# A change to a kernel

A Trainium2 kernel in raw Bass. Each change is traced through the code before it is run; then its result is given, and at the end why.

## The inputs

From the reference program:

~~~python
D_MODEL = 1024
BATCH = 1
SEQ = 512
DEPTH = 2
HEAD_DIM = 64
EPS = 1e-6
LRU_WIDTH = D_MODEL // 2
LRU_BLOCKS = 8
LRU_BLOCK = LRU_WIDTH // LRU_BLOCKS
LRU_CONV = 4
LRU_C = 8.0
SB_HEADS = 8
SB_WIDTH = SB_HEADS * HEAD_DIM
Q_BLOCK = 128
N_EVEN_SPLITS = 5
SWA_HEADS = D_MODEL // HEAD_DIM
SWA_KV_HEADS = 4
SWA_GROUP = SWA_HEADS // SWA_KV_HEADS
WINDOW = 128
D_FF = 2816
FFN_CONV = 3
N_EVEN = (DEPTH + 1) // 2
N_ODD = DEPTH // 2
N_MIXERS = 2
N_A = (DEPTH + 1) // 2
N_B = DEPTH // 2
N_SUB = 3
FFN_RES = 0.5
MLA_HEADS = 16
Q_LORA = 384
KV_LORA = 256
QK_NOPE = 64
QK_ROPE = 32
V_HEAD = 64
ROPE_THETA = 10000.0
DIL_GROUPS = ((128, 1), (512, 4), (2048, 16))
N_GROUPS = 3
DIL_HEADS = 16
DIL_HEAD_DIM = 64
DIL_BLOCK = 128
DIL_WIDTH = DIL_HEADS * DIL_HEAD_DIM
N_BUCKETS = 32
MAX_DISTANCE = 2048
_drawn_inputs = setup_inputs
def setup_inputs(seed=0):
    out = dict(first_inputs(seed))
    for name, value in second_inputs(seed + 1).items():
        if name != "x":
            out[name + "_2"] = value
    return out
def setup_inputs(seed=0):
    import zlib
    import numpy as np
    out = dict(_drawn_inputs(seed))
    spreads = {}
    factors = {'norm_mix_g': 8.0,
     'norm_ffn_g': 6.512,
     'ev_conv_b': 3.673,
     'ev_ba': 8.0,
     'ev_bx': 8.0,
     'ev_qn_g': 8.0,
     'ev_kn_g': 8.0,
     'od_qn_g': 8.0,
     'od_kn_g': 8.0,
     'od_sinks': 60.288,
     'ffn_conv_b': 8.0,
     'mla_q_norm_2': 64.0,
     'mla_kv_norm_2': 26.176,
     'norm_pre_2': 8.0,
     'norm_post_2': 8.0,
     'b_mod_2': 8.0,
     'ffn_w_gate_2': 3.416,
     'ffn_w_up_2': 3.176,
     'ffn_w_down_2': 3.186,
     'mla_w_in_2': 3.182,
     'mla_w_q_up_2': 3.504,
     'mla_w_kv_up_2': 3.199,
     'mla_w_o_2': 3.22,
     'dil_w_in_2': 3.238,
     'dil_w_o_2': 3.248,
     'rel_bias_2': 36.19}
    for name, (base, spread) in spreads.items():
        noise = np.random.default_rng([zlib.crc32(name.encode()), seed]).standard_normal(out[name].shape)
        drawn = base * np.exp(spread * noise) if base else spread * noise
        out[name] = __import__('jax').numpy.asarray(drawn.astype(out[name].dtype))
    for name, factor in factors.items():
        out[name] = (out[name] * factor).astype(out[name].dtype)
    return out
~~~

## The kernel

This version passes the check below. Parts that the changes do not touch are left out, as marked.

~~~python
import math
from contextlib import ExitStack
import numpy as np
import concourse.bass as bass
from concourse import mybir
F32 = mybir.dt.float32
F32R = mybir.dt.float32r
ACT = mybir.ActivationFunctionType
ALU = mybir.AluOpType
AX = mybir.AxisListType
EPS = 1e-6
NEG = -float(2.0 ** 100)
S = 512
P = 128
# ... lines 15 to 30 left out
    for half in (0, 1):
        at = 11 * half
# ... lines 33 to 65 left out
    at, out = 0, {}
# ... lines 67 to 75 left out
def const_arrays():
    i = np.arange(P)
    c = {}
# ... lines 79 to 86 stand in the diff
    c["adiag"] = (i[:, None] // 32 == np.arange(4)[None, :]) * 1.0
    half = 16
    freqs = np.float32(10000.0) ** (-np.arange(half, dtype=np.float32) / np.float32(half))
    ang = (np.arange(S, dtype=np.float32)[:, None] * freqs[None, :].astype(np.float32)).astype(np.float64)
    cos, sin = np.cos(ang).T, np.sin(ang).T
    trig = np.zeros((P, S))
    trig[64:80], trig[80:96] = cos, cos
# ... lines 94 to 100 stand in the diff
    large = 16 + (np.log(d / np.float32(16)) / np.float32(math.log(2048 / 16)) * np.float32(16)).astype(np.int32)
    return np.where(dist < 16, dist, np.minimum(large, 31))
# ... lines 103 to 110 left out
    return np.ascontiguousarray(np.concatenate([o0, o1, o2], axis=1))
class Signal:
    def __init__(self, handle, step=1):
        self.handle, self.step, self.n, self.at = handle, step, 0, {}
    def up(self, *names):
        self.n += self.step
        for name in names:
            self.at[name] = self.n
        return self.handle, self.step
# ... lines 120 to 128 left out
    def wait_ge(self, signal, name):
        value = signal.at.get(name, 0) if self.counting else signal.at[name]
        if self.passed.get(signal, 0) < value:
            self.passed[signal] = value
            self.e.wait_ge(signal.handle, value)
# ... lines 134 to 136 left out
class Ring:
    def __init__(self, *banks):
        self.banks, self.at = banks, 0
    def next(self):
        self.at += 1
        return self.banks[(self.at - 1) % len(self.banks)]
def program(nc, xt, wst, mst, crow, vec, cst, trig, oh, tab, wax, out, bvec, lse):
    with ExitStack() as ctx:
        sem = lambda n: ctx.enter_context(nc.semaphore(n))
        base, limit = 16512, 229368
        pos = [base]
        ctx.enter_context(nc.sbuf_tensor("arena", [P, (limit - base) // 4 - 16], F32))
        def at(name, offset, shape, dt=F32):
            n = 4
            for s in shape[1:]:
                n *= s
            assert offset + n <= limit, (name, offset + n, limit)
            return nc.alloc_sbuf_tensor_at(name, shape, dt, offset=offset)
        def sb(name, shape, dt=F32):
            n = 4
            for s in shape[1:]:
                n *= s
            t = at(name, pos[0], shape, dt)
            pos[0] += (n + 31) // 32 * 32
            return t
# ... lines 162 to 164 left out
        hh_off = pos[0]
        HH = sb("HH", [P, 8, S], F32R)
        hl_off = pos[0]
        HL = sb("HL", [P, 8, S], F32R)
        ph = (pos[0] + 127) // 128 * 128
        pos[0] = ph + 79872
# ... lines 171 to 174 left out
        whi = sb("whi", [P, SPLIT, BT * 128], F32R)
        mraw = sb("mraw", [P, 2, 1024])
# ... lines 177 to 188 stand in the diff
        SQ = sb("SQ", [P, S])
        RS = sb("RS", [P, 2, S])
        TT = sb("TT", [P, 4, S])
        small = sb("small", [P, 160])
        ps = ctx.enter_context(nc.psum_tensor("ps", [P, 8, 512], F32))
# ... lines 194 to 196 left out
        T = [TT[:, i, :] for i in range(4)] + [TX[:]]
# ... lines 198 to 207 left out
        Q = at("Q", ph + 16384, [P, 4, S])
        K = at("K", ph + 24576, [P, 4, S])
        VV = at("VV", ph + 32768, [P, 4, S])
        XC = at("XC", ph + 40960, [P, 4, S])
        RR = at("RR", ph + 49152, [P, 4, S])
        GI = at("GI", ph + 57344, [P, 4, S])
# ... lines 214 to 222 stand in the diff
        V2 = at("V2", ph + 20480, [P, 4, 256])
        PP = [at("PP%d" % i, ph + 24576 + 4096 * i, [P, 4, 256]) for i in range(3)]
# ... lines 225 to 241 left out
        QK = [at("QK%d" % i, ph + 16384 + 12288 * i, [P, 6, S]) for i in range(2)]
# ... lines 243 to 251 left out
        def col(name, i=0, w=1):
            a = cols[name][0] + i
            return V[:, a:a + w]
# ... lines 255 to 266 left out
        mm_done = Signal(sem("mm_done"))
# ... lines 268 to 271 left out
        a_mix = Signal(sem("a_mix"))
        v_mod = Signal(sem("v_mod"))
        v_norm = Signal(sem("v_norm"))
        v_ffn = Signal(sem("v_ffn"))
        v_mix = Signal(sem("v_mix"))
        g_done = Signal(sem("g_done"))
# ... lines 278 to 280 left out
        c_in = {n: Signal(sem("c_in_" + n), 16) for n, _ in CONST_WIDTHS}
# ... lines 282 to 287 left out
        signals = [mm_done, whi_made, wlo_made, a_norm, a_ffn, a_mix, v_mod, v_norm, v_ffn, v_mix, g_done]
        signals += w_in + m_in + m0_in + list(c_in.values()) + bb_in
# ... lines 290 to 303 stand in the diff
        stage_starts += range(240, 271)
        free_blocks = [b for b in range(20, nblocks) if b not in stage_starts]
# ... lines 306 to 311 left out
        def tensor_engine(lane):
            e = lane.e
            owner, main = {}, [Ring(4, 5, 6, 7)]
            def take(key, banks):
                bank = banks.next()
                for signal, name in freed.get(owner.get(bank), ()):
                    lane.wait_ge(signal, name)
                owner[bank], bank_of[key] = key, bank
                return ps[:, bank, :]
# ... lines 321 to 327 left out
            def proj(keys, nk, sh, sl, ready, between=None, ks=None):
                o = {}
                for k in ks or range(nk):
                    for key in keys:
                        wh, wl, names = weights(1)
                        o[key] = take(key, main[0]) if k == 0 else ps[:, bank_of[key], :]
                        lane.wait_ge(*ready(k))
                        e.matmul(o[key], wh, sh(k), start=k == 0, stop=False)
                        e.matmul(o[key], wh, sl(k), start=False, stop=False)
                        ins = e.matmul(o[key], wl, sh(k), start=False, stop=k == nk - 1)
                        if k == nk - 1:
                            names = names + [key]
                        if names:
                            ins.then_inc(*mm_done.up(*names))
                    if between is not None:
                        between(k)
# ... lines 344 to 360 left out
            hh, hl = (lambda k: HH[:, k, :]), (lambda k: HL[:, k, :])
# ... lines 362 to 364 left out
            def sums(o, src, rhs, at_, first=False):
                for j in range(4):
                    ins = e.matmul(o[:, 4 * j + at_:4 * j + at_ + rhs.shape[1]], src[:, 128 * j:128 * j + 128], rhs,
                                   start=first and j == 0, stop=j == 3, skip_group_check=True)
                return ins
# ... lines 370 to 377 left out
            def norm_total(s, idle=8):
                o, one = take(("tot", s), sum_bank), C["ones"][:, 0:1]
# ... lines 380 to 390 left out
            def post_norm(layer, sub, last=False):
                s, one = ("q", layer, sub), C["ones"][:, 0:1]
# ... lines 393 to 414 left out
            def qk_norm(stage, i, m, banks):
                o = take(("qkn", stage, m), banks)
                lane.wait_ge(c_in["blk"], "in")
                lane.wait_ge(a_mix, ("qks", stage, m))
                e.matmul(o, C["blk"][:], T[i % 2], start=True, stop=True).then_inc(*mm_done.up(("qkn", stage, m)))
            def ffn(tag, s):
                main[0] = Ring(*range(8))
                ph_, pl_ = PH[tag], PL[tag]
                for half in (0, 1):
# ... lines 424 to 429 left out
                    for m in range(8):
                        proj([("d", tag, half, m)], 11, lambda k: ph_[:, k, :], lambda k: pl_[:, k, :],
                             lambda k: (v_ffn, ("pl", tag, 11 * half + k)))
            def out_proj(stage, sh, sl, ready):
# ... lines 434 to 440 stand in the diff
                    o = take(key, banks)
                    lane.wait_ge(wax_in, "wax")
                    e.matmul(o, WAX[:, w, :], XC[:, m, :], start=True, stop=True).then_inc(*mm_done.up(key))
            def even():
                first, second = Ring(0, 1, 2, 3), Ring(4, 5, 6, 7)
                ready = normed(("f", 0, 0))
                main[0] = first
                proj([("xr", 0), ("gr", 0), ("xr", 1), ("gr", 1)], 8, hh, hl, ready)
                main[0] = second
                proj([("xr", 2), ("gr", 2), ("xr", 3), ("gr", 3)], 8, hh, hl, ready,
                     lambda k: lru_gates(k - 4, first) if k in (4, 5) else None)
# ... lines 452 to 502 stand in the diff
                proj([("qk", "od", m) for m in range(4)], 8, hh, hl, ready)
                def heads_norm(m):
                    at_ = dict(zip((2, 5) if len(od_norms[m]) > 1 else (3,), od_norms[m]))
# ... lines 506 to 509 left out
            def swa():
                sb_, tb_, ob = Ring(0, 1, 2, 3), Ring(4, 5, 6), Ring(7)
# ... lines 512 to 532 left out
                def heads_out(s):
                    n, g = s // 4, s % 4
                    half, c0 = 64 * (g % 2), 0 if n else 1
                    if g % 2 == 0:
                        take(("swo", n, g // 2), ob)
                    o = ps[:, bank_of[("swo", n, g // 2)], :]
                    for c in range(c0, 2):
                        lane.wait_ge(*((a_mix, ("px", s, 0)) if c == 0 else (v_mix, ("px", s, 1))))
                        lane.wait_ge(a_mix, ("v2", n - 1 + c))
                        ins = e.matmul(o[half:half + 64, :], V2[:, n - 1 + c, 64 * g:64 * g + 64], PTS[s % 3][:, c, :],
                                       start=c == c0, stop=c == 1)
                    ins.then_inc(*mm_done.up(("swo", s)))
                def bias():
# ... lines 546 to 561 left out
            def mla():
# ... lines 563 to 599 left out
                def heads_out(s):
                    h, n = s // 4, s % 4
                    half = 64 * (h % 2)
                    if n == 0 and h % 2 == 0:
                        take(("mo", h // 2), ob)
                    o = ps[:, bank_of[("mo", h // 2)], :]
                    lane.wait_ge(a_mix if n % 2 else v_mix, ("mx", s))
                    lane.wait_ge(a_mix, ("vm", h // 8, 3))
                    for c in range(n + 1):
                        ins = e.matmul(o[half:half + 64, n * 128:(n + 1) * 128], VM[:, c, 64 * h:64 * h + 64],
                                       PTM[s % 3][:, 128 * c:128 * c + 128], start=c == 0, stop=c == n)
                    ins.then_inc(*mm_done.up(("mo", s)))
# ... lines 612 to 622 left out
            def dilated():
                ready = normed(("p", 1, 1))
# ... lines 625 to 635 left out
                def logits(c, hh_):
                    qk, hs = QK[c % 2], slice(64 * hh_, 64 * hh_ + 64)
# ... lines 638 to 670 left out
                def values(c, hh_):
# ... lines 672 to 674 left out
                    blk = 0
# ... lines 676 to 683 left out
                    for r in range(4):
                        lane.wait_ge(a_mix, ("pd", c, hh_, blk // 4))
                        e.matmul(tok_view(oh_, 1, r), vn[:, 4 + r, fs], PD[:, 128 * blk:128 * blk + 128], start=False, stop=False,
                                 skip_group_check=True)
# ... lines 688 to 742 left out
                main[0] = ob
                out_part((7,), range(8))
# ... lines 745 to 751 stand in the diff
            first_norm(0, 1)
            ffn("f0", ("f", 0, 1))
            first_norm(1, 0)
            odd()
            lane.wait_ge(c_in["ident"], "in")
# ... lines 757 to 774 left out
        def scalar_engine(lane):
            e = lane.e
            def bank(key):
                return ps[:, bank_of[key], :]
# ... lines 779 to 894 left out
            def out_proj(stage, s, before, residual):
                for m in range(8):
# ... lines 897 to 904 left out
                    e.activation(Y[stage][:, m, :], bank(key), ACT.Copy).then_inc(*a_norm.up(("y", s, m)))
# ... lines 906 to 910 left out
            def qk_square(stage, i, m, prev):
                key = ("qk", stage, m)
                lane.wait_ge(mm_done, key)
                if i >= 2:
                    lane.wait_ge(v_mix, ("qk", stage, prev))
                e.activation(T[i % 2], bank(key), ACT.Square).then_inc(*a_mix.up(("qks", stage, m)))
            def qk_rsqrt(stage, i, m):
                y = RS[:, i % 2, :]
                lane.wait_ge(mm_done, ("qkn", stage, m))
                e.activation(y, bank(("qkn", stage, m)), ACT.Ln, bias=EPSC[:, 0:1], scale=1.0 / 64).then_inc(
                    *a_mix.up(("qkl", stage, m)))
# ... lines 922 to 928 stand in the diff
                    *a_mix.up(("xc0", m)))
                lane.wait_ge(mm_done, ("gr", m))
# ... lines 931 to 933 left out
                e.activation(z, bank(("gr", m)), ACT.Square).then_inc(*a_mix.up(("g0", m)))
                lane.wait_ge(v_mix, ("g1", m))
                e.activation(z, z, ACT.Tanh, scale=math.sqrt(2.0 / math.pi)).then_inc(*a_mix.up(("g2", m)))
            def lru_gates(m):
                lane.wait_ge(mm_done, ("lr", m))
                e.activation(RR[:, m, :], bank(("lr", m)), ACT.Sigmoid, bias=col("ba", m)).then_inc(*a_mix.up(("rr", m)))
                freed[("lr", m)] = ((a_mix, ("rr", m)),)
                lane.wait_ge(mm_done, ("li", m))
                if m >= 2:
                    lane.wait_ge(v_mix, ("gi", m - 2))
                e.activation(T[2 + m % 2], bank(("li", m)), ACT.Sigmoid, bias=col("bx", m)).then_inc(*a_mix.up(("ri", m)))
# ... lines 945 to 956 left out
            def lru_root(m):
                lane.wait_ge(v_mix, ("d", m))
                e.activation(XC[:, m, :], XC[:, m, :], ACT.Exp, scale=0.5).then_inc(*a_mix.up(("sqr", m)))
            def lru_high(m):
                lane.wait_ge(v_mix, ("ya", m))
                e.activation(YH[:, m, :], T[4], ACT.Copy).then_inc(*a_mix.up(("yh", m)))
            def even():
# ... lines 964 to 973 left out
                lru_gates(2)
                lru_gates(3)
# ... lines 976 to 981 stand in the diff
                for q in range(4):
                    lane.wait_ge(mm_done, ("vv", q))
                    e.activation(VV[:, q, :], bank(("vv", q)), ACT.Copy).then_inc(*a_mix.up(("vv", q)))
                    freed[("vv", q)] = ((a_mix, ("vv", q)),)
                for i, m in enumerate(ev_order):
                    feed(8)
                    if i - 1 in lru_steps:
# ... lines 989 to 1031 stand in the diff
                    for i in od_norms[m]:
                        qk_square("od", i, i, i - 2)
# ... lines 1034 to 1036 left out
                for q in range(4):
                    lane.wait_ge(mm_done, ("v2", q))
                    e.activation(V2[:, q, :], bank(("v2", q))[:, 0:256], ACT.Copy).then_inc(*a_mix.up(("v2", q)))
                    freed[("v2", q)] = ((a_mix, ("v2", q)),)
            def swa():
                def front(s):
                    c0, s_, pp = 0 if s >= 4 else 1, smr[s % 4], PP[s % 3]
                    lane.wait_ge(v_mix, ("neg", s))
                    for j in range(4):
                        p = pp[:, j, 128 * c0:256]
                        e.activation(p, p, ACT.Exp, bias=s_[:, j:j + 1], accum_out=s_[:, 12 + j:13 + j]).then_inc(
# ... lines 1048 to 1056 left out
                def keep(s):
                    n, g = s // 4, s % 4
                    if g % 2:
                        a_ = 4 * (g // 2)
                        src = bank(("swo", n, g // 2)).rearrange("p (j q) -> p j q", j=4)
                        lane.wait_ge(mm_done, ("swo", s))
                        e.activation(HH[:, a_:a_ + 4, n * 128:(n + 1) * 128], src, ACT.Copy).then_inc(
                            *a_mix.up(("swh", n, g // 2)))
                def bias():
# ... lines 1066 to 1078 left out
            def mla():
# ... lines 1080 to 1134 left out
                def keep(s):
                    if s % 8 == 7:
                        m = s // 8
                        lane.wait_ge(mm_done, ("mo", s))
                        e.activation(HH[:, m, :], bank(("mo", m)), ACT.Copy).then_inc(*a_mix.up(("mh", m)))
# ... lines 1140 to 1150 left out
            def dilated():
# ... lines 1152 to 1192 left out
                def keep(m):
                    lane.wait_ge(v_mix, ("yf", m))
                    lane.wait_ge(mm_done, ("dl", 7, 8))
                    e.activation(HH[:, m, :], YF[:, m, :], ACT.Copy).then_inc(*a_mix.up(("dh", m)))
# ... lines 1197 to 1217 left out
            def first_gain(m):
                lane.wait_ge(v_mod, "amb")
                lane.wait_ge(v_mod, ("step", m))
                e.activation(AM[:, 0, m:m + 1], MOD[:, 1, m:m + 1], ACT.Identity, bias=small[:, 8 + m:9 + m],
                             scale=gain_of("mix_g", 0)[:, m:m + 1]).then_inc(*a_norm.up(("am0", m)))
# ... lines 1223 to 1280 left out
        def vector_engine(lane):
            e = lane.e
            def bank(key):
                return ps[:, bank_of[key], :]
            def mod_step(n):
                v, j = divmod(n, 8)
                raw = MR0[:, n, :] if n < 16 else mraw[:, n % 2, :]
                lane.wait_ge(mod_load(n), n)
                lane.wait_ge(a_norm, "c" if v < 12 else "c2")
                e.tensor_tensor_reduce(out=raw, in0=raw, in1=CB[:], scale=1.0, scalar=0.0, op0=ALU.mult, op1=ALU.add,
                                       accum_out=MOD[:, v, j:j + 1]).then_inc(*v_mod.up(("step", n)))
                if j == 7 and v >= 2:
                    bias = col("ada_b", 8 * v, 8) if v < 12 else col("b_mod", 8 * (v - 12), 8)
                    lane.wait_ge(v_mod, ("step", n))
                    e.tensor_tensor(MOD[:, v, :], MOD[:, v, :], bias, ALU.add).then_inc(*v_mod.up(("mod", v)))
# ... lines 1296 to 1315 left out
                e.tensor_scalar(h, total, -0.5 / 1024, -0.5 * EPS, ALU.mult, ALU.add).then_inc(*v_norm.up(("half", s)))
# ... lines 1317 to 1327 left out
                    ins = e.tensor_scalar(dst[:, 128 * j:128 * j + 128], C["ident"][:], tok[k + 3][:, j:j + 1], None, ALU.mult)
# ... lines 1329 to 1341 left out
            def modulate(s, v, idx, after=None, update=None):
                R = bank(("root", s))
                def low(m):
# ... lines 1345 to 1404 left out
            def post_norm(layer, sub, stage, last=False):
# ... lines 1406 to 1434 left out
                def update(m):
                    e.scalar_tensor_tensor(y[:, m, :], y[:, m, :], GM[:, idx, m:m + 1], bank(("root", s)), ALU.mult,
                                           ALU.mult).then_inc(*v_norm.up(("yn", s, m)))
                    lane.wait_ge(v_norm, ("yn", s, m))
                    e.tensor_tensor(X[:, m, :], X[:, m, :], y[:, m, :], ALU.add).then_inc(*v_norm.up(("x", s, m)))
# ... lines 1440 to 1506 left out
            def out_proj(stage, s, gate=None):
                if gate is None:
                    gains(s)
                for m in range(8):
# ... lines 1511 to 1514 left out
                    if gate is not None:
                        residual(key, gate, m, ("x", s, m))
                    else:
# ... lines 1518 to 1543 stand in the diff
            def lru_conv(m):
                x, xc = bank(("xr", m)), XC[:, m, :]
                lane.wait_ge(a_mix, ("xc0", m))
                for s_, j in ((1, 2), (2, 1), (3, 0)):
                    if s_ > 1:
                        lane.wait_ge(v_mix, ("xc%d" % (s_ - 1), m))
                    e.scalar_tensor_tensor(xc[:, s_:S], x[:, 0:S - s_], col("cw", 4 * j + m), xc[:, s_:S], ALU.mult,
                                           ALU.add).then_inc(*v_mix.up(("xc%d" % s_, m), ("xc", m)))
# ... lines 1552 to 1554 left out
                e.tensor_scalar(z, z, 0.044715, 1.0, ALU.mult, ALU.add).then_inc(*v_mix.up(("g0", m)))
# ... lines 1556 to 1558 left out
                e.scalar_tensor_tensor(GE[:, m, :], z, 1.0, g, ALU.add, ALU.mult).then_inc(*v_mix.up(("ge", m)))
# ... lines 1560 to 1562 left out
                e.tensor_tensor(GI[:, m, :], T[2 + m % 2], XC[:, m, :], ALU.mult).then_inc(*v_mix.up(("gi", m)))
# ... lines 1564 to 1580 left out
            def even():
# ... lines 1582 to 1594 left out
                for i in range(8):
                    feed(8)
                    if i - 1 in lru_steps:
                        lru_low(lru_steps.index(i - 1))
                    if i in lru_steps:
# ... lines 1600 to 1651 stand in the diff
                    c0, s_ = 0 if n else 1, smr[s % 4]
                    b = bank_of[("sc", s, 0)]
                    sc = ps[:, b:b + 2, :].rearrange("p a (h k) -> p (a h) k", h=2)
# ... lines 1655 to 1672 left out
                def scale(s):
# ... lines 1674 to 1688 left out
                def keep(s):
                    n, g = s // 4, s % 4
                    if g % 2:
                        a_, key = 4 * (g // 2), ("swo", n, g // 2)
                        src = bank(key).rearrange("p (j q) -> p j q", j=4)
                        sl = slice(n * 128, (n + 1) * 128)
                        keep_low(HL[:, a_:a_ + 4, sl], src, HH[:, a_:a_ + 4, sl], a_mix, ("swh", n, g // 2), ("swl", n, g // 2))
                        freed[key] = ((v_mix, ("swl", n, g // 2)),)
# ... lines 1697 to 1705 left out
            def mla():
# ... lines 1707 to 1710 left out
                        e.tensor_copy(CL[:, m, :], bank(("lat", m))).then_inc(*v_mix.up(("cl0", m)))
# ... lines 1712 to 1775 left out
                def keep(s):
                    if s % 8 == 7:
                        m = s // 8
                        keep_low(HL[:, m, :], bank(("mo", m)), HH[:, m, :], a_mix, ("mh", m), ("ml", m))
                        freed[("mo", m)] = ((v_mix, ("ml", m)),)
# ... lines 1781 to 1793 left out
            def dilated():
# ... lines 1795 to 1875 left out
                    e.tensor_tensor(YF[:, c, :], T[0], bank(("od", c)), ALU.mult).then_inc(*v_mix.up(("yf", c)))
                    freed[("od", c)] = ((v_mix, ("yf", c)),)
                def keep(m):
                    keep_low(HL[:, m, :], YF[:, m, :], HH[:, m, :], a_mix, ("dh", m), ("dy", m))
# ... lines 1880 to 1941 left out
            for m in range(8):
# ... lines 1943 to 1951 left out
                lane.wait_ge(a_norm, ("hh", s, m))
                e.scalar_tensor_tensor(HL[:, m, :], T[m % 5], MOD[:, 0, m:m + 1], HH[:, m, :].bitcast(F32), ALU.add,
                                       ALU.subtract).then_inc(*v_norm.up(("hl", s, m)))
# ... lines 1955 to 1958 left out
            e.tensor_scalar(small[:, 4:8], col("lam", 0, 4), -1.0, 0.0, ALU.mult, ALU.max).then_inc(*v_mod.up("lam0"))
            lane.wait_ge(v_mod, "lam0")
            lane.wait_ge(a_norm, "lam2")
# ... lines 1962 to 1971 stand in the diff
            ffn("f0", 0, ("f", 1, 0), gate=5)
            first_norm(1, 0)
            odd()
            lane.wait_ge(mm_done, ("v2", 3))
            lane.wait_ge(c_in["band"], "in")
# ... lines 1977 to 1983 left out
            lane.wait_ge(c_in["caus"], "in")
# ... lines 1985 to 1995 left out
            post_norm(1, 2, "b1", last=True)
        def gpsimd_engine(lane):
# ... lines 1998 to 2021 stand in the diff
            e.tensor_tensor(KRP[64:96, :], KRP[64:96, :], T[0][64:96, :], ALU.add).then_inc(*g_done.up("krp"))
            lane.wait_ge(g_done, "krp")
            def turn(h):
                q = QH[h % 3][64:96, :]
                lane.wait_ge(v_mix, (("rope", h), 1))
                e.tensor_tensor(q, q, T[1 + h % 2][64:96, :], ALU.add).then_inc(*g_done.up(("rope", h)))
            def spread_rope(h):
                if h >= 3:
                    lane.wait_ge(mm_done, ("ms", 4 * (h - 3) + 3))
                e.tensor_copy(KH[h % 3][64:96, :], KRP[64:96, :]).then_inc(*g_done.up(("kr", h)))
# ... lines 2032 to 2203 left out
def matrices(a):
    m = {}
    ev = a["ev_w_in"][0]
    m["ev_in"] = ev
    m["ev_out"] = a["ev_w_out"][0]
    od = a["od_w_in"][0]
# ... lines 2210 to 2216 left out
        for half in range(2):
# ... lines 2218 to 2316 left out
~~~

## The check

Each version is built for the chip and then run in the instruction-level simulator with its race detector on. The run must end, and the outputs must be finite and agree with the reference within bounds. A version can fail by a data race, a semaphore race, a deadlock, NaN or inf, wrong values, a read of memory that it has not written, or a refusal by the build. The simulator fills memory that was never written with NaN and refuses most reads of bytes that still belong to an earlier tile.

## Change 1, to the kernel above

~~~diff
--- before.py
+++ after.py
@@ -79,8 +79,9 @@
     c["ident"] = np.eye(P)
     c["ones"] = np.ones((P, P))
     c["blk"] = (i[:, None] // 64 == i[None, :] // 64) * 1.0
-    c["later"] = (i[:, None] > i[None, :]) * 1.0
-    c["tri"] = (i[:, None] < i[None, :]) * 1.0
+    c["nlater"] = (i[:, None] >= i[None, :]) * -1.0
+    c["nones"] = -np.ones((P, P))
+    c["tneg"] = np.where(i[:, None] >= i[None, :], NEG, 0.0)
     c["caus"] = np.concatenate([np.zeros((P, 384)), np.where(i[None, :] <= i[:, None], 0.0, NEG)], axis=1)
     j = np.arange(256)
     c["band"] = np.where((j[None, :] > i[:, None]) & (j[None, :] <= i[:, None] + 128), 0.0, NEG)
@@ -94,7 +95,7 @@
     trig[96:112], trig[112:128] = -sin, sin
     c["trig"] = trig
     return {k: v.astype(np.float32) for k, v in c.items()}
-CONST_WIDTHS = [("ident", 128), ("ones", 128), ("blk", 128), ("later", 128), ("tri", 128), ("caus", 512),
+CONST_WIDTHS = [("ident", 128), ("nlater", 128), ("nones", 128), ("tneg", 128), ("ones", 128), ("blk", 128), ("caus", 512),
                 ("band", 256), ("adiag", 4)]
 def bucket(dist):
     d = np.maximum(dist, 1).astype(np.float32)
@@ -177,12 +178,14 @@
         cb_off = pos[0]
         CB = sb("CB", [P, 1024])
         V = sb("V", [P, ncols])
+        cr_off = pos[0]
+        CR = {n: at("r_" + n, cr_off + 512 * i, [P, 128], F32R) for i, n in enumerate(("ident", "nlater", "nones", "tneg"))}
         C = {n: sb("c_" + n, [P, w]) for n, w in CONST_WIDTHS}
         MOD = sb("MOD", [P, 30, 8])
         AM = sb("AM", [P, 10, 8])
         GM = sb("GM", [P, 6, 8])
         CF = sb("CF", [P, 4])
-        QS = sb("QS", [P, 2])
+        QS = sb("QS", [P, 4])
         EPSC = sb("EPSC", [P, 1])
         GV = sb("GV", [P, 2])
         NR = sb("NR", [P, 40])
@@ -214,9 +217,10 @@
         GE = at("GE", ph + 65536, [P, 4, S])
         WAX = at("WAX", ph + 73728, [P, 8, 128])
         LN = [at("LN%d" % i, ph + 73728 + 2048 * i, [P, S]) for i in range(2)]
-        SPB = [at("SPB%d" % i, ph + 40960 + 10240 * i, [P, 1280]) for i in range(3)]
-        SNB = [at("SNB%d" % i, ph + 40960 + 10240 * i + 5120, [P, 1280]) for i in range(3)]
-        SNB += [at("SNB3", hh_off, [P, 1280]), at("SNB4", hl_off, [P, 1280])]
+        SPB = [at("SPB%d" % i, ph + 40960 + 5120 * i, [P, 1280]) for i in range(3)]
+        SPL = [at("SPL%d" % i, ph + 40960 + 5120 * i, [P, 1280], F32R) for i in range(3)]
+        SPH = [at("SPH%d" % i, ph + 56320 + 5120 * i, [P, 1280], F32R) for i in range(3)]
+        SNB = [at("SNB%d" % i, o, [P, 1280]) for i, o in enumerate((ph + 71680, hh_off, hl_off))]
         off, wid = [0, 512, 896, 1152], [512, 384, 256, 128]
         Q2 = at("Q2", ph, [P, 8, S])
         K2 = at("K2", ph + 16384, [P, 2, S])
@@ -290,14 +294,16 @@
         signals += x_in + [vec_in, cb_in, wax_in, oh_in, tab_in, trig_in, fv_out, x_out]
         signals += [max_out, max_in, top_out, top_in, sum_out, sum_in, inv_out, inv_in]
         bank_of, freed = {}, {}
-        st_slot = (0, 2, 4, 1, 3)
+        st_slot = (2, 3, 4, 2) + (0, 1, 3, 4, 2) * 6
         ev_order = (0, 4, 1, 5, 2, 6, 3, 7)
-        lru_steps = (1, 2, 4, 5)
+        lru_steps = (1, 2, 3, 4)
         od_norms = {4: (0, 1), 5: (2, 3), 6: (4, 5), 7: (6,), 8: (7,), 9: (8,), 10: (9,)}
         lat_sets = ((3, 4), (0, 1, 2))
         lat_order = lat_sets[0] + lat_sets[1]
         sd_at = [0, 128, 384, 640] + [896 + 128 * r for r in range(4)] + [1408 + 32 * r for r in range(4)]
         sd_wid = [128, 256, 256, 256] + [128] * 4 + [32] * 4
+        def block_of(i):
+            return i // 4, 3 - i % 4
         def mod_load(n):
             return m0_in[n] if n < 16 else m_in[n % 2]
         stage_starts = [28, 29, 30] + [b for first in (94, 114, 180) for b in range(first - 2, first + 3)]
@@ -434,7 +440,8 @@
                 main[0] = Ring(*range(8))
                 for m in range(8):
                     proj([("o", stage, m)], 8, sh, sl, ready)
-            ev_norms = Ring(2, 3)
+            ev_norms = Ring(2, 3, 2, 3, 2, 3, 2, 5)
+            zb = Ring(0, 1, 4, 3, 2, 5)
             def lru_gates(m, banks):
                 lane.wait_ge(v_mix, ("xc", m))
                 for key, w in ((("lr", m), m), (("li", m), 4 + m)):
@@ -452,51 +459,56 @@
                 main[0] = first
                 proj_rows([("vv", q) for q in range(4)], 8, 4, hh, hl, ready,
                           lambda k: lru_gates(k - 2, second) if k in (4, 5) else None)
-                main[0] = Ring(4, 5, 6, 7, 0, 1)
+                main[0] = Ring(6, 7, 5)
+                def heads(i, k):
+                    if i and k == 3:
+                        qk_norm("ev", i - 1, ev_order[i - 1], ev_norms)
+                    elif (i, k) in ((6, 5), (6, 7), (7, 1), (7, 5)):
+                        logits(2 * (i - 6) + (k > 5 if i == 6 else k > 1))
                 for i, m in enumerate(ev_order):
-                    proj([("qk", "ev", m)], 8, hh, hl, ready,
-                         lambda k: qk_norm("ev", i - 1, ev_order[i - 1], ev_norms) if i and k == 3 else None)
+                    proj([("qk", "ev", m)], 8, hh, hl, ready, lambda k: heads(i, k))
+            def logits(i):
+                h, kt = block_of(i)
+                half, n = 64 * (h % 2), wid[kt]
+                o = take(("z", h, kt), zb)
+                lane.wait_ge(v_mix, ("qk", "ev", 4 + h // 2))
+                e.matmul(o[:, 0:n], K[half:half + 64, h // 2, 128 * kt:128 * kt + 128], Q[half:half + 64, h // 2, S - n:S],
+                         start=True, stop=True)
+                lane.wait_ge(a_mix, "tneg")
+                e.matmul(o[:, 0:128], CR["ident"][:], CR["tneg"][:], start=False,
+                         stop=True, skip_group_check=True).then_inc(*mm_done.up(("z", h, kt)))
             def stick():
-                zb, vb, ob = Ring(0, 1, 2, 3), Ring(4, 5), Ring(6, 7)
-                def logits(h, kt):
-                    half, n = 64 * (h % 2), wid[kt]
-                    o = take(("z", h, kt), zb)
-                    lane.wait_ge(v_mix, ("qk", "ev", 4 + h // 2))
-                    e.matmul(o[:, 0:n], K[half:half + 64, h // 2, 128 * kt:128 * kt + 128], Q[half:half + 64, h // 2, S - n:S],
-                             start=True, stop=True).then_inc(*mm_done.up(("z", h, kt)))
-                def sums(h, kt):
-                    sp_, n = SPB[h % 3], wid[kt]
-                    o = take(("lat", h, kt), vb)
-                    lane.wait_ge(g_done, ("tri", h, kt))
-                    ins = e.matmul(o[:, 0:n], C["later"][:], sp_[:, off[kt]:off[kt] + n], start=True, stop=kt == 3)
-                    for k2 in range(kt + 1, 4):
+                ob = Ring(6, 7)
+                later, ones = CR["nlater"][:], CR["nones"][:]
+                def sums(i):
+                    h, kt = block_of(i)
+                    n, o = wid[kt], ps[:, bank_of[("z", h, kt)], :]
+                    lane.wait_ge(v_mix, ("spl", i))
+                    for k2 in range(kt, 4):
                         n2 = wid[k2]
-                        ins = e.matmul(o[:, n - n2:n], C["ones"][:], sp_[:, off[k2]:off[k2] + n2], start=False, stop=k2 == 3)
+                        for part in (SPH, SPL):
+                            ins = e.matmul(o[:, n - n2:n], later if k2 == kt else ones, part[h % 3][:, off[k2]:off[k2] + n2],
+                                           start=False, stop=k2 == 3 and part is SPL, skip_group_check=True)
                     ins.then_inc(*mm_done.up(("lat", h, kt)))
                 def heads_out(h, kt):
                     half, n = 64 * (h % 2), wid[kt]
                     if kt == 0 and h % 2 == 0:
                         take(("ob", h // 2), ob)
                     o = ps[:, bank_of[("ob", h // 2)], :]
-                    lane.wait_ge(g_done, ("wtri", h, kt))
+                    lane.wait_ge(a_mix, ("w", h, kt))
                     lane.wait_ge(a_mix, ("vv", kt))
-                    ins = e.matmul(o[half:half + 64, S - n:S], VV[:, kt, 64 * h:64 * h + 64], SNB[h % 5][:, off[kt]:off[kt] + n],
+                    ins = e.matmul(o[half:half + 64, S - n:S], VV[:, kt, 64 * h:64 * h + 64], SNB[h % 3][:, off[kt]:off[kt] + n],
                                    start=kt == 0, stop=kt == 3)
                     if kt == 3:
                         ins.then_inc(*mm_done.up(("so", h)))
-                logits(0, 3)
-                logits(0, 2)
                 qk_norm("ev", 7, ev_order[7], ev_norms)
-                logits(0, 1)
-                logits(0, 0)
-                for h in range(10):
-                    for j in range(4):
-                        if h < 7:
-                            logits(h + 1, 3 - j)
-                        if h < 8:
-                            sums(h, 3 - j)
-                        if 1 <= h < 9:
-                            heads_out(h - 1, j)
+                for t in range(3, 39):
+                    if 3 < t < 32:
+                        logits(t)
+                    if t < 35:
+                        sums(t - 3)
+                    if t >= 7:
+                        heads_out(*divmod(t - 7, 4))
             def odd():
                 main[0], norms = Ring(0, 1, 2, 3, 4, 5), Ring(6, 7)
                 ready = normed(("f", 1, 0))
@@ -745,7 +757,6 @@
             lane.wait_ge(c_in["ones"], "in")
             norm_total(("f", 0, 0), 5)
             even()
-            lane.wait_ge(c_in["later"], "in")
             stick()
             out_proj("ev", lambda k: YH[:, k, :] if k < 4 else HH[:, k, :], lambda k: YL[:, k, :] if k < 4 else HL[:, k, :],
                      lambda k: (v_mix, ("yl", k)))
@@ -922,7 +933,7 @@
                 lane.wait_ge(a_mix, ("qkl", stage, m))
                 e.activation(y, y, ACT.Exp, scale=-0.5).then_inc(*a_mix.up(("qke", stage, m)))
                 lane.wait_ge(a_mix, ("qke", stage, m))
-                e.activation(T[i % 2], y, ACT.Square).then_inc(*a_mix.up(("qkq", stage, m)))
+                e.activation(T[i % 2], y, ACT.Square, scale=math.sqrt(0.5 / 64)).then_inc(*a_mix.up(("qkq", stage, m)))
             def lru_conv(m):
                 lane.wait_ge(mm_done, ("xr", m))
                 e.activation(XC[:, m, :], bank(("xr", m)), ACT.Identity, bias=col("cb", m), scale=col("cw", 12 + m)).then_inc(
@@ -976,6 +987,9 @@
                 table("natural_log_exp_and_others")
                 feed(8)
                 lru_logs(0)
+                for n in ("ident", "nlater", "nones", "tneg"):
+                    lane.wait_ge(c_in[n], "in")
+                    e.activation(CR[n][:], C[n][:], ACT.Copy).then_inc(*a_mix.up(n))
                 for m in range(4):
                     lane.wait_ge(a_mix, ("th", m))
                     e.activation(RR[:, m, :], RR[:, m, :], ACT.Exp, scale=CF[:, m:m + 1]).then_inc(*a_mix.up(("lb", m)))
@@ -989,43 +1003,56 @@
                         lru_high(lru_steps.index(i - 1))
                     if i in lru_steps:
                         lru_root(lru_steps.index(i))
+                    if i == 7:
+                        logs(1)
+                        logs(2)
                     if i:
                         qk_rsqrt("ev", i - 1, ev_order[i - 1])
+                        if i == 6:
+                            logs(0)
+                        elif i == 7:
+                            logs(3)
                     qk_square("ev", i, m, ev_order[i - 2])
                     if i + 2 in lru_steps:
                         lru_logs(lru_steps.index(i + 2))
+            def logs(i):
+                (h, kt), l = block_of(i), T[st_slot[i]]
+                n = wid[kt]
+                l = l[:, 0:n]
+                lane.wait_ge(mm_done, ("z", h, kt))
+                if i < 2:
+                    lane.wait_ge(v_mix, ("gi", 3))
+                elif i == 2:
+                    lane.wait_ge(v_mix, ("yl", 3))
+                elif i in (4, 5):
+                    lane.wait_ge(v_mix, ("qk", "ev", ev_order[i + 2]))
+                else:
+                    lane.wait_ge(v_mix, ("a1", i - 5 if i > 5 else 0))
+                e.activation(l, bank(("z", h, kt))[:, 0:n], ACT.Abs).then_inc(*a_mix.up(("abs", i)))
+                lane.wait_ge(a_mix, ("abs", i))
+                e.activation(l, l, ACT.Exp, scale=-1.0).then_inc(*a_mix.up(("exp", i)))
+                lane.wait_ge(a_mix, ("exp", i))
+                e.activation(l, l, ACT.Ln, bias=1.0).then_inc(*a_mix.up(("log", i)))
             def stick():
-                def logs(h, kt):
-                    i, n = 4 * h + 3 - kt, wid[kt]
-                    l = T[st_slot[i % 5]][:, 0:n]
-                    lane.wait_ge(mm_done, ("z", h, kt))
-                    lane.wait_ge(v_mix, ("a2", i - 5) if i >= 5 else ("qk", "ev", ev_order[6 if i < 3 else 7]))
-                    e.activation(l, bank(("z", h, kt))[:, 0:n], ACT.Abs).then_inc(*a_mix.up(("abs", i)))
-                    lane.wait_ge(a_mix, ("abs", i))
-                    e.activation(l, l, ACT.Exp, scale=-1.0).then_inc(*a_mix.up(("exp", i)))
-                    lane.wait_ge(a_mix, ("exp", i))
-                    e.activation(l, l, ACT.Ln, bias=1.0).then_inc(*a_mix.up(("log", i)))
-                def weights_of(h, kt):
-                    w = SNB[h % 5][:, off[kt]:off[kt] + wid[kt]]
-                    lane.wait_ge(v_mix, ("wsub", h, kt))
-                    e.activation(w, w, ACT.Exp).then_inc(*a_mix.up(("wexp", h, kt)))
-                def keep(h):
-                    m = 4 + h // 2
-                    lane.wait_ge(mm_done, ("so", h))
-                    e.activation(HH[:, m, :], bank(("ob", h // 2)), ACT.Copy).then_inc(*a_mix.up(("yh", m)))
-                logs(0, 3)
-                logs(0, 2)
+                def weights_of(i):
+                    h, kt = block_of(i)
+                    n, o = wid[kt], off[kt]
+                    lane.wait_ge(mm_done, ("lat", h, kt))
+                    if h >= 3:
+                        lane.wait_ge(mm_done, ("so", h - 3))
+                    e.activation(SNB[h % 3][:, o:o + n], bank(("z", h, kt))[:, 0:n], ACT.Exp).then_inc(*a_mix.up(("w", h, kt)))
+                    freed[("z", h, kt)] = ((a_mix, ("w", h, kt)),)
                 qk_rsqrt("ev", 7, ev_order[7])
-                logs(0, 1)
-                logs(0, 0)
-                for h in range(10):
-                    for j in range(4):
-                        if h < 7:
-                            logs(h + 1, 3 - j)
-                        if h < 8:
-                            weights_of(h, 3 - j)
-                        if j == 3 and 1 <= h < 9 and (h - 1) % 2:
-                            keep(h - 1)
+                weights_of(0)
+                for t in range(4, 39):
+                    if t < 32:
+                        logs(t)
+                    if t < 35:
+                        weights_of(t - 3)
+                    if t % 8 == 6 and t > 6:
+                        m = 3 + t // 8
+                        lane.wait_ge(mm_done, ("so", 2 * (m - 4) + 1))
+                        e.activation(HH[:, m, :], bank(("ob", m - 4)), ACT.Copy).then_inc(*a_mix.up(("yh", m)))
             def odd():
                 feed(8)
                 for m in range(4, 11):
@@ -1518,26 +1545,20 @@
                         gained_add(s, m - 1)
                         lane.wait_ge(a_norm, ("y", s, m))
                         cross(s, m, Y[stage][:, m, :])
-            def qk_half(stage, i, m):
-                key = ("qkn", stage, m)
-                lane.wait_ge(a_mix, ("qkl", stage, m))
-                e.tensor_scalar(T[2 + i % 2], bank(key), -0.5 / 64, -0.5 * EPS, ALU.mult, ALU.add).then_inc(
-                    *v_mix.up(("qkh", stage, m)))
-                freed[key] = ((v_mix, ("qkh", stage, m)),)
             def qk_scale(stage, i, m, dst, gain):
                 key, q, y = ("qk", stage, m), T[i % 2], RS[:, i % 2, :]
                 lane.wait_ge(a_mix, ("qkq", stage, m))
-                lane.wait_ge(v_mix, ("qkh", stage, m))
-                e.tensor_tensor(q, q, T[2 + i % 2], ALU.mult).then_inc(*v_mix.up(("qkm", stage, m)))
+                e.scalar_tensor_tensor(q, bank(("qkn", stage, m)), 64 * EPS, q, ALU.add, ALU.mult).then_inc(
+                    *v_mix.up(("qkm", stage, m)))
+                freed[("qkn", stage, m)] = ((v_mix, ("qkm", stage, m)),)
                 lane.wait_ge(v_mix, ("qkm", stage, m))
-                e.scalar_tensor_tensor(y, q, 1.5, y, ALU.add, ALU.mult).then_inc(*v_mix.up(("qkr", stage, m)))
+                e.scalar_tensor_tensor(y, q, 1.5, y, ALU.subtract, ALU.mult).then_inc(*v_mix.up(("qkr", stage, m)))
                 lane.wait_ge(v_mix, ("qkr", stage, m))
                 e.scalar_tensor_tensor(dst, bank(key), gain, y, ALU.mult, ALU.mult).then_inc(*v_mix.up(key))
                 freed[key] = ((v_mix, key),)
             def ev_norm(i):
                 m = ev_order[i]
-                qk_half("ev", i, m)
-                qk_scale("ev", i, m, Q[:, m, :] if m < 4 else K[:, m - 4, :], QS[:, 0:1] if m < 4 else col("evk"))
+                qk_scale("ev", i, m, Q[:, m, :] if m < 4 else K[:, m - 4, :], QS[:, 0:1] if m < 4 else QS[:, 2:3])
             def keep_low(dst_l, src, dst_h, signal, name, up):
                 lane.wait_ge(signal, name)
                 e.tensor_tensor(dst_l, src, dst_h.bitcast(F32), ALU.subtract).then_inc(*v_mix.up(up))
@@ -1600,52 +1621,43 @@
                         lru_scan(lru_steps.index(i))
                     if i + 1 in lru_steps:
                         lru_power(lru_steps.index(i + 1))
+                    if i == 7:
+                        softplus(1)
                     if i:
                         ev_norm(i - 1)
+                    if i >= 6:
+                        softplus(2 * i - 12)
+            def softplus(i):
+                (h, kt), l = block_of(i), T[st_slot[i]]
+                n, o = wid[kt], off[kt]
+                full, hi, low = (x[h % 3][:, o:o + n] for x in (SPB, SPH, SPL))
+                lane.wait_ge(a_mix, ("log", i))
+                if h >= 3:
+                    lane.wait_ge(mm_done, ("lat", h - 3, 0))
+                e.scalar_tensor_tensor(full, bank(("z", h, kt))[:, 0:n], 0.0, l[:, 0:n], ALU.max, ALU.add).then_inc(
+                    *v_mix.up(("a1", i)))
+                lane.wait_ge(v_mix, ("a1", i))
+                e.tensor_copy(hi, full).then_inc(*v_mix.up(("sph", i)))
+                lane.wait_ge(v_mix, ("sph", i))
+                e.tensor_tensor(low, full, hi.bitcast(F32), ALU.subtract).then_inc(*v_mix.up(("spl", i)))
             def stick():
-                def softplus(h, kt):
-                    i, n, o = 4 * h + 3 - kt, wid[kt], off[kt]
-                    z, l = bank(("z", h, kt))[:, 0:n], T[st_slot[i % 5]][:, 0:n]
-                    lane.wait_ge(a_mix, ("log", i))
-                    if h >= 3:
-                        lane.wait_ge(mm_done, ("lat", h - 3, 0))
-                    e.scalar_tensor_tensor(SPB[h % 3][:, o:o + n], z, 0.0, l, ALU.max, ALU.add).then_inc(*v_mix.up(("a1", i)))
-                    if h >= 5:
-                        lane.wait_ge(mm_done, ("so", h - 5))
-                    e.scalar_tensor_tensor(SNB[h % 5][:, o:o + n], z, 0.0, l, ALU.min, ALU.subtract).then_inc(
-                        *v_mix.up(("a2", i)))
-                    freed[("z", h, kt)] = ((v_mix, ("a2", i)),)
-                def less(h, kt):
-                    i, n = 4 * h + 3 - kt, wid[kt]
-                    w = SNB[h % 5][:, off[kt]:off[kt] + n]
-                    lane.wait_ge(mm_done, ("lat", h, kt))
-                    lane.wait_ge(v_mix, ("a2", i))
-                    e.tensor_tensor(w, w, bank(("lat", h, kt))[:, 0:n], ALU.subtract).then_inc(*v_mix.up(("wsub", h, kt)))
-                    freed[("lat", h, kt)] = ((v_mix, ("wsub", h, kt)),)
-                softplus(0, 3)
-                softplus(0, 2)
+                softplus(3)
                 ev_norm(7)
-                softplus(0, 1)
-                softplus(0, 0)
-                for h in range(10):
-                    mod_step(29 + h)
-                    for j in range(4):
-                        if h < 8:
-                            less(h, 3 - j)
-                        if j == 3 and 1 <= h < 9 and (h - 1) % 2:
-                            p = (h - 1) // 2
-                            keep_low(HL[:, 4 + p, :], bank(("ob", p)), HH[:, 4 + p, :], a_mix, ("yh", 4 + p), ("yl", 4 + p))
-                            freed[("ob", p)] = ((v_mix, ("yl", 4 + p)),)
-                        if h < 7:
-                            softplus(h + 1, 3 - j)
+                for t in range(4, 40):
+                    if t < 32:
+                        softplus(t)
+                    if t % 3 == 1 and t < 34:
+                        mod_step(29 + (t - 4) // 3)
+                    if t % 8 == 7 and t > 7:
+                        p = t // 8 - 1
+                        keep_low(HL[:, 4 + p, :], bank(("ob", p)), HH[:, 4 + p, :], a_mix, ("yh", 4 + p), ("yl", 4 + p))
+                        freed[("ob", p)] = ((v_mix, ("yl", 4 + p)),)
             def odd():
                 feed(8)
                 for m in range(4, 11):
                     feed(8 if m < 10 else 16)
                     for i in od_norms[m]:
-                        qk_half("od", i, i)
-                    for i in od_norms[m]:
-                        qk_scale("od", i, i, Q2[:, i, :] if i < 8 else K2[:, i - 8, :], QS[:, 1:2] if i < 8 else col("odk"))
+                        qk_scale("od", i, i, Q2[:, i, :] if i < 8 else K2[:, i - 8, :], QS[:, 1:2] if i < 8 else QS[:, 3:4])
             def swa():
                 def front(s):
                     n, g = s // 4, s % 4
@@ -1962,10 +1974,11 @@
             e.tensor_tensor(small[:, 4:8], small[:, 4:8], small[:, 0:4], ALU.add).then_inc(*v_mod.up("lam1"))
             lane.wait_ge(v_mod, "lam1")
             e.tensor_scalar(CF[:], small[:, 4:8], -8.0, None, ALU.mult).then_inc(*v_mod.up("cf"))
-            e.tensor_scalar(QS[:, 0:1], col("evq"), 0.125, None, ALU.mult).then_inc(*v_mod.up("qs0"))
-            e.tensor_scalar(QS[:, 1:2], col("odq"), 0.125, None, ALU.mult).then_inc(*v_mod.up("qs"))
+            e.tensor_scalar(QS[:, 0:1], col("evq"), -0.125, None, ALU.mult).then_inc(*v_mod.up("qs0"))
+            e.tensor_scalar(QS[:, 1:2], col("odq"), -0.125, None, ALU.mult).then_inc(*v_mod.up("qs1"))
+            e.tensor_scalar(QS[:, 2:3], col("evk"), -1.0, None, ALU.mult).then_inc(*v_mod.up("qs2"))
+            e.tensor_scalar(QS[:, 3:4], col("odk"), -1.0, None, ALU.mult).then_inc(*v_mod.up("qs"))
             even()
-            lane.wait_ge(mm_done, ("qk", "ev", ev_order[7]))
             stick()
             out_proj("ev", ("f", 0, 1), gate=2)
             first_norm(0, 1)
@@ -1998,24 +2011,7 @@
             e = lane.e
             e.memset(EPSC[:], EPS).then_inc(*g_done.up("eps"))
             e.memset(GV[:], 1.0).then_inc(*g_done.up("one"))
-            lane.wait_ge(c_in["tri"], "in")
-            first = [(0, kt) for kt in (3, 2, 1, 0)]
-            def keys_before(h, kt):
-                i, o = 4 * h + 3 - kt, off[kt]
-                lane.wait_ge(v_mix, ("a1", i))
-                e.tensor_tensor(SPB[h % 3][:, o:o + 128], SPB[h % 3][:, o:o + 128], C["tri"][:], ALU.mult).then_inc(
-                    *g_done.up(("tri", h, kt)))
-            def weights_before(h, kt):
-                w = SNB[h % 5][:, off[kt]:off[kt] + 128]
-                lane.wait_ge(a_mix, ("wexp", h, kt))
-                e.tensor_tensor(w, w, C["tri"][:], ALU.mult).then_inc(*g_done.up(("wtri", h, kt)))
-            for h, kt in first:
-                keys_before(h, kt)
-            for h in range(8):
-                for kt in (3, 2, 1, 0):
-                    weights_before(h, kt)
-                    if h < 7:
-                        keys_before(h + 1, kt)
+            lane.wait_ge(g_done, "one")
             lane.wait_ge(mm_done, ("o", "ev", 7))
             e.memset(TB[32:33, :], NEG).then_inc(*g_done.up("neg"))
             lane.wait_ge(v_mix, ("krp", 1))
~~~

### Trace

1. Hunks in order.
- Constants: `later` and `tri` go; `nlater`, `nones` and `tneg` come, and the `CONST_WIDTHS` order changes.
- `CR`: four F32R views from `cr_off`, 512 bytes apart. `QS` grows to 4 columns.
- Buffers: `SPB`/`SPL`/`SPH` get 3 slots each, and `SNB` 3 slots.
- `st_slot`, `lru_steps` and `block_of` change.
- PE: new rings `ev_norms`, `zb` and main (6,7,5); `logits` moves partly into `even`; `sums` accumulates into the z bank.
- ACT: `qkq` is scaled, `CR` copies are added, and `logs`/`weights_of` are rescheduled.
- DVE: `qk_half` is removed, signs are flipped, `softplus` splits hi/low, and `mod_step` is respaced.
- `QS` scalings are negated, one DVE wait is dropped, and GpSimd masking is removed.

2. `CR` aliases. A 128-column constant takes 512 bytes, and the first four of `CONST_WIDTHS` are ident, nlater, nones, tneg, the same order as `CR`. Each view lies on its own constant. Growth is one constant, 512 bytes; `ncols` and other sizes are left out, so no total can be formed. `QS` at 16 bytes still rounds to 32.

3. Can the in-place copy of ident race with DVE's `C["ident"]` reads? The earlier reads feed root, then `hh`, which ACT itself produced before `even`. Later DVE reads follow `lane.wait_ge(a_mix, ("log", i))`, which is past "tneg". ACT waits for each `c_in`. The values 1, 0, -1 and -2^100 are powers of two or zero, so rounding loses nothing. Closed.

4. Signs of the norm. `qkq` is y²·0.5/64. Then (sum + 64·EPS)·q = 0.5·y²·(mean+EPS). Subtracting 1.5 gives the negated Newton factor, and `QS` columns 0 to 3 are all negated. Both q and k come out positive. The `QS` name "qs" is now the last of the four increments, so a wait on it covers all.

5. Block arithmetic. Output partitions are keys and columns are queries. `tneg[key, query]` is NEG for key >= query, the complement of the old `tri`, added over `o[:, 0:128]`, the diagonal block since queries start at S-n = 128·kt. Masked z is about -2^100: Exp(-|z|) is 0, Ln(1) is 0, max(z,0) is 0, so softplus is 0. `nlater` with `>=` includes the key itself, so z minus the sum is log-sigmoid minus later softplus. Exp of masked entries is 0. No inf arises.

6. PSUM bits. The fp32 logits matmul has `start=True` over n columns; the mask and sums use `start=False`, so they add. The Trainium skill's PSUM page says a matmul without `first_mm` adds where the bit is set. No other start touches that bank before `w`, as step 7 shows. ACT and DVE reads do not change the bits.

7. Banks.
- Gates of m=2,3 leave owners 4: lr2, 5: li2, 6: lr3, 7: li3; vv holds 0 to 3.
- qk i=0..7 take 6,7,5,6,7,5,6,7. Norms 0..7 take 2,3,2,3,2,3,2,5.
- z 0..5 take 0,1,4,3,2,5, and z6 takes 0 again.
- z0 and z1 follow vv0 and vv1; z2 follows lr2; z3 follows norm 5, freed by `qkm`; norm 7 follows qk 5; z4 follows norm 6; z5 follows norm 7.
- z6 waits for `w` of z0. "ob" takes 6,7,6,7, first behind qk 6 and 7.

Could ACT still be reading a norm bank when `qkm` frees it? `qkm` follows `qkq`, which follows Ln. Closed. `sums(i)` waits for `spl(i)`, which follows `log(i)`, so Abs and `a1` have both read the bank before PE writes again.

8. Deadlock, at the transition. PE at i=6 issues z0 (k=5) and z1 (k=7); at i=7 z2 (k=1), norm 6 (k=3) and z3 (k=5). ACT at i=6: rsqrt 5, logs 0, square 6. At i=7: logs 1, logs 2, rsqrt 6, logs 3, square 7. DVE at i=6: norm 5, softplus 0; at i=7: softplus 1, norm 6, softplus 2; then softplus 3, norm 7. z3 needs norm 5, available from DVE i=6. logs 3 needs `a1` 0, available. logs 2 needs `yl` 3 from DVE i=5. Norm 6 needs square 6, which needs no logits after z0. No cycle.

9. Steady state.
- t=4: logits 4, sums 1; ACT logs 4, weights 1.
- t=7: sums 4 and heads_out(0,0), which needs weights 3, issued at ACT t=6.
- t=15: weights 12 (h=3) waits `so` 0, from PE t=10. softplus 12 at t=12 waits `lat`(0,0), from PE t=6.
- t=23: ob 2 needs `yl` 4, from DVE t=15, after ACT keep at t=14.
- t=38: heads_out(7,3), then ACT keeps m=7; DVE t=39 does p=3. `mod_step` runs for t=4,7,..,31, ten calls, 29 to 38 as before.

10. T slots. i=0 T2, 1 T3, 2 T4, 3 T2, 4 T0, 5 T1, 6 T3, 7 T4, 8 T2, 9 T0. For i>5 the wait is `a1`(i-5), and each slot's previous holder is exactly i-5 (T3: 1, T4: 2, T2: 3, T0: 4). logs 4 and 5 wait for norms 6 and 7, the last users of T0 and T1. logs 0 and 1 wait `gi` 3, the last printed T2/T3 use; the old `qk_half` already used those slots in this loop.

11. SBUF reuse.
- SPB spans ph+40960 to 56320, SPH 56320 to 71680, SNB0 71680 to 76800, inside the 79872 phase. These cover XC, RR, GI, GE, WAX and LN.
- The first write is softplus 0, at DVE i=6, after `lru_low(3)` at i=5 waited for `yh` 3; gates by PE ended long before.
- SNB0 is written only after `lat`, so after that too.
- SNB1 and SNB2 lie over HH/HL planes 0 to 2. Their first write waits for `lat`(1,3), which PE issues after every projection. The dropped DVE wait guarded only DVE writes there, now gone.
- `low` overwrites `full` in place after `sph`, elementwise, with `hi` elsewhere. SPH and SPL are written as F32R by DVE.

12. `lru_steps` (1,2,3,4). `lru_logs(2)` moves to ACT i=1, after `lru_root(0)` waited for ("d",0); `lru_logs(3)` follows root 1. Is LN[0] read later than "d"? The bodies of `lru_logs` and the scan are left out, so this stays open. For T4, `lru_low` of m precedes the scan of m+1 in each DVE trip, as steps 1 and 2 already required.

13. Odd stage. Norm banks alternate 6,7, freed by `qkm`, which needs only ACT work on earlier norms, so pairs progress. GpSimd loses its masks; no printed reader of ("tri",..) or ("wtri",..) remains. PE waits ("w",..) instead, and GpSimd still waits for the last output projection before the TB memset.

14. Weighing. No certain fault appears. The riskiest new access is the second PE write into a z bank that ACT and DVE have read, closed by `lane.wait_ge(v_mix, ("spl", i))`. Residual doubt lies in the unseen LRU bodies and the unseen space total. The forecast is a pass.

Verdict before the run: it passes the check (chance of passing: 80 in 100).

### Result

The version read memory that it had not written, or went out of bounds.

~~~text
RuntimeError: Attempt to read data for sbuf tensor c_ident_62 (id: 20) accessed memory that's potentially conflicting with
  - r_ident_58 (line 155, 
~~~

## Trying a fix

The message says that a read of `c_ident_62` met bytes held by `r_ident_58`; line 155 is where a tensor is placed, and the rest is cut. `CR` puts `r_ident` at `cr_off`, where `sb` then puts `c_ident`. The scalar engine's new copy writes `CR["ident"]` from `C["ident"]`, so those bytes belong to `r_ident`. Later code still reads the old name: the vector line with `C["ident"][:]` and `tok`, and likely left-out code behind the late `c_in["ident"]` wait. Step 3 weighed values and order only. The change's `CR` line set it off. A repair must leave `c_ident` unwritten. Reading both mask operands as the loaded fp32 constants needs no space and no edit of left-out readers. `nlater` and `nones` have no printed reader by their old names after the copies, so they stay.

~~~diff
--- before.py
+++ after.py
@@ -180,5 +180,5 @@
         V = sb("V", [P, ncols])
         cr_off = pos[0]
-        CR = {n: at("r_" + n, cr_off + 512 * i, [P, 128], F32R) for i, n in enumerate(("ident", "nlater", "nones", "tneg"))}
+        CR = {n: at("r_" + n, cr_off + 512 * (i + 1), [P, 128], F32R) for i, n in enumerate(("nlater", "nones"))}
         C = {n: sb("c_" + n, [P, w]) for n, w in CONST_WIDTHS}
         MOD = sb("MOD", [P, 30, 8])
@@ -475,10 +475,12 @@
                 e.matmul(o[:, 0:n], K[half:half + 64, h // 2, 128 * kt:128 * kt + 128], Q[half:half + 64, h // 2, S - n:S],
                          start=True, stop=True)
-                lane.wait_ge(a_mix, "tneg")
-                e.matmul(o[:, 0:128], CR["ident"][:], CR["tneg"][:], start=False,
+                lane.wait_ge(c_in["ident"], "in")
+                lane.wait_ge(c_in["tneg"], "in")
+                e.matmul(o[:, 0:128], C["ident"][:], C["tneg"][:], start=False,
                          stop=True, skip_group_check=True).then_inc(*mm_done.up(("z", h, kt)))
             def stick():
                 ob = Ring(6, 7)
                 later, ones = CR["nlater"][:], CR["nones"][:]
+                lane.wait_ge(a_mix, "nones")
                 def sums(i):
                     h, kt = block_of(i)
@@ -988,5 +990,5 @@
                 feed(8)
                 lru_logs(0)
-                for n in ("ident", "nlater", "nones", "tneg"):
+                for n in ("nlater", "nones"):
                     lane.wait_ge(c_in[n], "in")
                     e.activation(CR[n][:], C[n][:], ACT.Copy).then_inc(*a_mix.up(n))
~~~

Nothing writes `c_ident` after its load, so every reader keeps its owner. The mask product in fp32 is exact, since its factors are 0, 1 and -2^100. The `CR` offsets still meet their own constants, and no space is added. The explicit wait on "nones" replaces the one that "tneg" gave. The remaining risks are the in-place copies and the `full`/`low` pair, which read one name and write another, and hidden LRU lines. A pass is likelier than not. Chance of passing: 77 in 100.

The patched version passed the check.

The passing run confirms that the double use of the identity's bytes was the fault; the patched version was not run on a chip. The patch cures it: `c_ident` keeps a single name. It gives up the F32R operands of the mask product, while the mask still accumulates in the z bank. Giving `CR["ident"]` bytes of its own would also mend it, if 512 bytes are free. The sentence "A repair must leave `c_ident` unwritten" is too strict: making every later reader of the identity use `CR["ident"]`, viewed as F32 where needed, would also remove the read under the old name (not run). The message does not name the engine that made the refused read. One later reader's line is printed, but the lines that call it are left out, and the try's mention of further left-out readers is a guess. No run tested the added wait on "nones" alone.

## Why change 1 failed

The check refuses most reads of bytes under one tensor's name when the last write to them went through another tensor laid over them, whatever the values are. The rule comes from the check's text and the message. Before the change no printed line wrote the identity's bytes through another tensor, so its readers met the bytes that the load had written. The identity holds only 0 and 1, which the copy leaves unchanged, so a chip would most likely read the right values (not run).

The trace in hindsight. Step 3 went wrong. Step 2's finding that "Each view lies on its own constant" is true, but an exact overlap is still an overlap of two tensors. Step 3 wrote "Closed" on order and rounding: it had the later DVE reads in hand, but never asked whether a read under the old name is still allowed.

The printed code showed the difference: four names go through the `CR` copy loop, and ident alone of them has a printed reader outside the stick path. Step 14's "No certain fault appears" was false too: it named a PSUM write as the riskiest access and left out the alias.

The slot, bank and loop numbers of steps 7 to 10 stand on a recount. Step 12's open question about `LN` did not stop the patched version from passing, and neither did the in-place copies that remain for nlater and nones.

To carry over. When a change lays a second-typed tensor over an existing one and writes through the new name, list every later read of those bytes by name. Most reads under the old name, with no write under that name in between, are refused by this checker even if the values are identical. A fresh write under the old name makes its reads legal again, as with `SPB`, which `softplus` writes anew before it reads it.
